# A change to a kernel

A Trainium2 kernel in raw Bass. Each change is traced through the code before it is run; then its result is given, and at the end why.

## The inputs

From the reference program:

~~~python
D_MODEL = 2048
BATCH = 1
SEQ = 512
DEPTH = 1
CHUNK = 64
D_MIX = D_MODEL
D_RWKV = D_MIX // 2
RWKV_HEAD = 64
RWKV_HEADS = D_RWKV // RWKV_HEAD
D_CONV = D_MIX - D_RWKV
CONV_WIDTH = 3
D_IN = 3 * D_RWKV + 3 * D_CONV
LORA_DECAY = 64
LORA_AAA = 64
LORA_GATE = 160
GN_EPS = 64e-5
RMS_EPS = 1e-6
PEER_HEADS = 8
PEER_NKEYS = 128
PEER_EXPERTS = PEER_NKEYS * PEER_NKEYS
PEER_QDIM = 512
PEER_HALF = PEER_QDIM // 2
PEER_TOPK = 16
PEER_BLOCK = 128
kernel_name = "hymba_rwkv7_shortconv_peer_block"
_drawn_inputs = setup_inputs
def setup_inputs(seed: int = 0) -> dict:
    key = jax.random.key(seed)
    ks = jax.random.split(key, 32)
    f32 = jnp.float32
    L, D = DEPTH, D_MODEL
    def nrm(k, shape, scale):
        return jax.random.normal(k, shape, f32) * scale
    x = jax.random.normal(ks[0], (BATCH, SEQ, D), f32)
    norm_mix = 1.0 + nrm(ks[1], (L, D), 0.02)
    w_in = nrm(ks[2], (L, D, D_IN), D ** -0.5)
    mu_rkv = jax.random.uniform(ks[3], (L, 3 * D_RWKV), f32)
    mu_lora = jax.random.uniform(ks[4], (L, 3, D), f32)
    w0 = -3.0 + nrm(ks[5], (L, D_RWKV), 1.0)
    w1 = nrm(ks[6], (L, D, LORA_DECAY), D ** -0.5)
    w2 = nrm(ks[7], (L, LORA_DECAY, D_RWKV), 0.5 * LORA_DECAY ** -0.5)
    a0 = nrm(ks[8], (L, D_RWKV), 0.5)
    a1 = nrm(ks[9], (L, D, LORA_AAA), D ** -0.5)
    a2 = nrm(ks[10], (L, LORA_AAA, D_RWKV), 0.5 * LORA_AAA ** -0.5)
    g1 = nrm(ks[11], (L, D, LORA_GATE), D ** -0.5)
    g2 = nrm(ks[12], (L, LORA_GATE, D_RWKV), LORA_GATE ** -0.5)
    k_k = 0.85 + nrm(ks[13], (L, D_RWKV), 0.05)
    k_a = 1.0 + nrm(ks[14], (L, D_RWKV), 0.05)
    r_k = nrm(ks[15], (L, RWKV_HEADS, RWKV_HEAD), 0.1)
    gn_w = 1.0 + nrm(ks[16], (L, D_RWKV), 0.02)
    gn_b = nrm(ks[17], (L, D_RWKV), 0.02)
    conv_w = nrm(ks[18], (L, CONV_WIDTH, D_CONV), CONV_WIDTH ** -0.5)
    w_out = nrm(ks[19], (L, D_MIX, D), D_MIX ** -0.5)
    norm_ffn = 1.0 + nrm(ks[20], (L, D), 0.02)
    peer_wq = nrm(ks[21], (L, D, PEER_HEADS * PEER_QDIM), D ** -0.5)
    peer_keys = nrm(ks[22], (L, PEER_HEADS, 2, PEER_NKEYS, PEER_HALF), PEER_HALF ** -0.5)
    peer_u = nrm(ks[23], (L, PEER_EXPERTS, D), D ** -0.5)
    peer_v = nrm(ks[24], (L, PEER_EXPERTS, D), 0.05)
    norm_final = 1.0 + nrm(ks[25], (D,), 0.02)
    return {"x": x, "norm_mix": norm_mix, "w_in": w_in, "mu_rkv": mu_rkv, "mu_lora": mu_lora,
            "w0": w0, "w1": w1, "w2": w2, "a0": a0, "a1": a1, "a2": a2, "g1": g1, "g2": g2,
            "k_k": k_k, "k_a": k_a, "r_k": r_k, "gn_w": gn_w, "gn_b": gn_b, "conv_w": conv_w,
            "w_out": w_out, "norm_ffn": norm_ffn, "peer_wq": peer_wq, "peer_keys": peer_keys,
            "peer_u": peer_u, "peer_v": peer_v, "norm_final": norm_final}
def setup_inputs(seed=0):
    import zlib
    import numpy as np
    out = dict(_drawn_inputs(seed))
    spreads = {}
    factors = {'w1': 6.065,
     'w2': 6.091,
     'k_k': 5.28,
     'k_a': 3.438,
     'gn_w': 8.0,
     'gn_b': 8.0,
     'norm_ffn': 8.0,
     'peer_wq': 2.991,
     'peer_keys': 3.007,
     'peer_u': 3.329,
     'peer_v': 2.988,
     'norm_final': 2.724}
    for name, (base, spread) in spreads.items():
        noise = np.random.default_rng([zlib.crc32(name.encode()), seed]).standard_normal(out[name].shape)
        drawn = base * np.exp(spread * noise) if base else spread * noise
        out[name] = __import__('jax').numpy.asarray(drawn.astype(out[name].dtype))
    for name, factor in factors.items():
        out[name] = (out[name] * factor).astype(out[name].dtype)
    return out
~~~

## The kernel

This version passes the check below. Parts that the changes do not touch are left out, as marked.

~~~python
from contextlib import ExitStack
import concourse.bass as bass
from concourse import mybir
F32 = mybir.dt.float32
I32 = mybir.dt.int32
U32 = mybir.dt.uint32
ALU = mybir.AluOpType
ACT = mybir.ActivationFunctionType
AX_X = mybir.AxisListType.X
P = 128
T, D = 512, 2048
SPAN = 256
SPANS = T // SPAN
BLOCKS = SPAN // P
KT = D // P
CHUNK = 64
CHUNKS = SPAN // CHUNK
HALF = 64
D_RWKV = D // 2
PAIRS = D_RWKV // P
CONVS = D_RWKV // P
LEVELS = 6
W_TILES = 6 * PAIRS
LORA_W, LORA_A, LORA_G = 64, 64, 160
LORA = LORA_W + LORA_A + LORA_G
HEADS, HALVES, NKEYS, TOPK = 8, 2, 128, 16
SIDES = HEADS * HALVES
Q_TILES = 2 * SIDES
PICKS = HEADS * TOPK
RMS_EPS, GN_EPS = 1e-6, 64e-5
EXP_M_HALF = 0.6065306597126334
FAR = -3.0e38
GELU_C, GELU_S = 0.044715, 0.7978845608028654
# ... lines 34 to 41 left out
for _name, _n in (("ident", P), ("head_ones", P), ("head_mean", P), ("eye", CHUNK), ("before", CHUNK),
                  ("upto", CHUNK), ("low0", CHUNK), ("up", LEVELS * CHUNK), ("keep", SPAN), ("iota16", TOPK)):
    CON[_name] = (sum(n for _, n in CON.values()), _n)
N_CON = sum(n for _, n in CON.values())
# ... lines 46 to 51 stand in the diff
    def __len__(self):
        return len(self.names)
    def after(self, n, name):
        return n * len(self.names) + self.names.index(name) + 1
# ... lines 56 to 60 left out
NORM1 = Steps("mean_sq", "inv", "scaled")
NORM2 = Steps("sum0", "sum1", "sum2", "sum3", "mean_sq", "inv", "scaled")
PICKED = Steps("shifted", "expert_parts", "row", "row_f", "row_hot", "row_part", "row_expert", "col", "col_f", "col_hot",
               "col_part", "col_expert", "expert", "gate_sum", "gate_inv", "gates")
GELU = Steps("square", "cube", "inner", "half", "coef")
FIN = Steps("mean_sq", "inv", "out")
def scan_order():
    order = []
    for pair in range(CHUNKS // 2):
# ... lines 70 to 75 left out
        for c in both:
            order += [(c, name, 0) for name in ("rhs", "SA", "Y", "dS")]
    return order
# ... lines 79 to 85 stand in the diff
            return ctx.enter_context(nc.sbuf_tensor(name, shape, dt))
        def sem(name):
            return ctx.enter_context(nc.semaphore(name))
# ... lines 89 to 91 left out
        yT = sb("yT", [P, KT, SPAN])
        ring = sb("ring", [P, RING, D])
        gath = sb("gath", [P, GATHERS, D])
        acc = sb("acc", [P, BLOCKS, D])
        h2 = sb("h2", [P, BLOCKS, D])
        S_COLS = 33 * CHUNK * PAIRS
        S = sb("S", [P, S_COLS])
# ... lines 99 to 103 left out
        state = sb("state", [P, 2, PAIRS * CHUNK])
        ssq = sb("ssq", [P, 8])
        rstd = sb("rstd", [P, 8])
        pick_i = sb("pick_i", [P, BLOCKS, PICKS], I32)
        gates = sb("gates", [P, BLOCKS, PICKS])
        dots = sb("dots", [P, BLOCKS, PICKS])
        gel = sb("gel", [P, 2, PICKS])
        p_end = sb("p_end", [P, PAIRS, CHUNKS])
        banks = [ctx.enter_context(nc.psum_tensor(f"bank{i}", [P, 512], F32)) for i in range(8)]
        def v(name, i, n=1):
            return vec[:, VEC[name][0] + i:VEC[name][0] + i + n]
        def c_(name, i=0, n=None):
            o, w = CON[name]
            return con[:, o + i:o + i + (w if n is None else n)]
# ... lines 118 to 123 left out
        R_c, A_c, B_c, K_c, bonus = chan
# ... lines 125 to 138 left out
        B_t, K_t, V_t, L_T, LK_T, X, X_T, W_b, M_b = ([bufs[9 * q + i] for q in range(2)] for i in range(9))
        rhs_b, SA_b, sum_b = bufs[18:21]
        y_c = [wide[0][:, 0:SPAN], wide[1][:, 0:SPAN]]
# ... lines 142 to 155 stand in the diff
            return S[:, t0 - n:t0]
        top_s = take(BLOCKS * SIDES * TOPK).rearrange("p (b s k) -> p b s k", b=BLOCKS, s=SIDES)
        top_i = take(BLOCKS * SIDES * TOPK).bitcast(U32).rearrange("p (b s k) -> p b s k", b=BLOCKS, s=SIDES)
        cand_s = take(BLOCKS * PICKS).rearrange("p (b n) -> p b n", b=BLOCKS)
        cand_i = take(BLOCKS * PICKS).bitcast(U32).rearrange("p (b n) -> p b n", b=BLOCKS)
# ... lines 161 to 167 stand in the diff
        p1 = p0 + 2 * PICKS * TOPK
        top_f = S[:, p1:p1 + SIDES * TOPK]
# ... lines 170 to 172 left out
        e_2 = S[:, p1 + 640:p1 + 640 + PICKS]
        g_e = S[:, p1 + 768:p1 + 768 + PICKS]
# ... lines 175 to 180 stand in the diff
        ring_ready = [sem(f"ring_ready{i}") for i in range(RING)]
        ring_used = sem("ring_used")
        norm_act, norm_dve = sem("norm_act"), sem("norm_dve")
        turned = sem("turned")
        turned_out = sem("turned_out")
        lora_split = sem("lora_split")
        lora_mm, lora_act = sem("lora_mm"), sem("lora_act")
        tile_out = sem("tile_out")
        z_mm, z_act = sem("z_mm"), sem("z_act")
        exp_act = sem("exp_act")
        mix = sem("mix")
# ... lines 192 to 198 stand in the diff
        res_loaded = sem("res_loaded")
        norm2_act, norm2_dve = sem("norm2_act"), sem("norm2_dve")
        turned2, turned2_out = sem("turned2"), sem("turned2_out")
        score_mm, score_out = sem("score_mm"), sem("score_out")
        pick = sem("pick")
        pick_act = sem("pick_act")
        gathered = [sem(f"gathered{i}") for i in range(GATHERS)]
        row_used = sem("row_used")
# ... lines 207 to 212 stand in the diff
        TK_SIDE = 5 * BLOCKS
        TK_HEAD = 6 * BLOCKS
# ... lines 215 to 228 left out
        def side_after(span, side):
            return span * PICK_SPAN + (side + 1) * TK_SIDE + (side // 2) * TK_HEAD
# ... lines 231 to 244 stand in the diff
        block = ctx.enter_context(nc.Block())
        @block.sync
        def _(sp):
# ... lines 248 to 258 stand in the diff
                sp.dma_start(lora_cur, A["lora_in"]).then_inc(lora_loaded, 16)
                for i in range(W_TILES):
                    m, slot, _ = ring_item(span, i)
                    if m >= RING:
                        sp.wait_ge(ring_used, m - RING + 1)
                    sp.dma_start(ring[:, slot, :], A["w_in"][i]).then_inc(ring_ready[slot], 16)
                m, slot, _ = ring_item(span, W_TILES)
                sp.wait_ge(ring_used, m - RING + 1)
                sp.dma_start(ring[:, slot, :], A["g2"]).then_inc(ring_ready[slot], 16)
                for k in range(KT):
                    m, slot, _ = ring_item(span, W_TILES + 1 + k)
                    sp.wait_ge(ring_used, m - RING + 1)
                    sp.dma_start(ring[:, slot, :], A["w_out"][k * P:(k + 1) * P, :]).then_inc(ring_ready[slot], 16)
# ... lines 272 to 291 stand in the diff
            def tile(span, i, item, rhs, n):
                _, slot, ready = ring_item(span, item)
                if i >= 4:
                    pe.wait_ge(*tile_taken(span, i - 4))
                pe.wait_ge(ring_ready[slot], ready)
# ... lines 297 to 300 left out
            def turn(src, sem_in, ready, done):
# ... lines 302 to 309 left out
            def pair_mm(bank, lhsT, rhs, terms=1):
                for h in range(PAIRS):
                    for q in range(2):
                        rows = slice(q * HALF, (q + 1) * HALF)
# ... lines 314 to 317 left out
            for span in range(SPANS):
# ... lines 319 to 362 left out
                for i, (c, name, l) in enumerate(ORDER):
                    q = c % 2
                    n = span * CHUNKS + c
                    ts = slice(c * CHUNK, (c + 1) * CHUNK)
# ... lines 367 to 369 left out
                    def cols(buf):
                        return lambda h, _=0: buf[:, h * CHUNK:(h + 1) * CHUNK]
                    def chn(buf):
                        return lambda h, _=0: buf[:, h, ts]
                    def eye(h, par):
# ... lines 375 to 387 left out
                    elif name == "RB_T":
                        mm = pair_mm(bank, [chn(B_c)], [chn(R_c)])
# ... lines 390 to 396 stand in the diff
                        pe.wait_ge(*scan_done(span, c, "W", l))
                        if l > 1:
                            pe.wait_ge(*scan_done(span, c, "X_T", l - 1))
                        mm = pair_mm(bank, [cols(X_T[q])], [cols(W_b[q])])
                    elif name == "X_T":
                        pe.wait_ge(*scan_done(span, c, "W", l))
# ... lines 403 to 470 left out
                pe.wait_ge(turned2_out, NB8 * (span + 1))
                pe.wait_ge(res_loaded, 16 * 4 * (span + 1))
# ... lines 473 to 475 left out
                        scores(i // 2 - 1)
# ... lines 477 to 482 stand in the diff
                    act.wait_ge(x_loaded, 16 * BLOCKS * (span + 1))
                    if span:
                        act.wait_ge(turned2_out, NB8 * span)
                    act.activation(yT[:, 8 * b:8 * b + 8, :], x_in[:, b, :].rearrange("p (k t) -> p k t", k=8),
                                   ACT.Square, accum_out=ssq[:, b:b + 1]).then_inc(norm_act, 1)
# ... lines 488 to 523 left out
                for i, (c, name, l) in enumerate(ORDER):
# ... lines 525 to 528 left out
                    src = banks[i % 8][:, :]
                    if name == "Y":
                        dst = yT[:, 0:PAIRS, c * CHUNK:(c + 1) * CHUNK]
                        src = src.rearrange("p (h t) -> p h t", h=PAIRS)
                    else:
                        dst = {"B_t": B_t[q], "K_t": K_t[q], "V_t": V_t[q], "W": W_b[q], "rhs": rhs_b, "SA": SA_b}[name]
# ... lines 535 to 540 stand in the diff
                    act.activation(y_sq[h % 2], y_c[h % 2], ACT.Square).then_inc(outn_act, 1)
                    act.wait_ge(var_mm, n + 1)
# ... lines 543 to 549 stand in the diff
                    b, k4 = divmod(n, 4)
                    act.wait_ge(turned2, span * NB8 + n + 1)
                    act.activation(hT_v[:, 4 * k4:4 * k4 + 4, PAD + b * P:PAD + (b + 1) * P],
                                   banks[n][:, :].rearrange("p (k t) -> p k t", k=4), ACT.Copy).then_inc(turned2_out, 1)
                def score_copy(s):
# ... lines 555 to 558 left out
                    act.activation(sc[s % 2], banks[4 + s % 2][:, 0:SPAN].rearrange("p (b n) -> p b n", b=BLOCKS),
                                   ACT.Copy).then_inc(score_out, 1)
                for i in range(Q_TILES):
                    act.wait_ge(ring_used, span * RING_PER_SPAN + W_TILES + 1 + KT + i + 1)
                    if i >= 4:
                        act.wait_ge(score_mm, span * SIDES + (i - 4) // 2 + 1)
                    act.activation(q_T[i % 4], banks[i % 4][:, 0:SPAN], ACT.Copy).then_inc(tile_out, 1)
# ... lines 566 to 586 stand in the diff
                n = [start]
                def step(ins):
                    n[0] += 1
                    ins.then_inc(signal, 1)
# ... lines 591 to 596 stand in the diff
            dve.wait_ge(zeroed, 2)
            for span in range(SPANS):
                step = chain(lora_split, 4 * span)
                dve.wait_ge(lora_loaded, 16 * (span + 1))
                for j, (c0, c1) in enumerate(((0, 64), (64, 128), (128, LORA))):
# ... lines 602 to 607 stand in the diff
                step = chain(norm_dve, span * BLOCKS * len(NORM1))
# ... lines 609 to 615 left out
                for n in range(NB8):
                    b, k4 = divmod(n, 4)
                    dve.wait_ge(turned, span * NB8 + n + 1)
                    gain = v("norm_mix", 4 * k4, 4).unsqueeze(2).to_broadcast([P, 4, P])
# ... lines 620 to 625 stand in the diff
                    if h == 0:
                        dve.wait_ge(lora_mm, 3 * (span + 1))
                    dve.wait_ge(z_act, 2 * n + 1)
# ... lines 629 to 634 stand in the diff
                        dve.wait_ge(*tile_taken(span, 3 * h + j))
# ... lines 636 to 651 stand in the diff
                    step(dve.tensor_tensor(kk, kk_raw, nrm, ALU.mult))
                    step(dve.tensor_tensor(kk_sq, kk, sig_a, ALU.mult))
                    step(dve.tensor_tensor(B_c[:, h, :], kk_sq, e_n, ALU.mult))
# ... lines 655 to 660 stand in the diff
                    n = span * CONVS + t
                    i = 3 * PAIRS + 3 * t
                    bx, bb = (i + 1) % 4, (i + 2) % 4
# ... lines 664 to 713 stand in the diff
                    dve.wait_ge(mean_mm, n + 1)
# ... lines 715 to 718 left out
                    step(dve.tensor_scalar(y_t[2], y_t[1], v("gn_w", h), v("gn_b", h), ALU.mult, ALU.add))
# ... lines 720 to 741 stand in the diff
                    dve.wait_ge(score_out, span * SIDES + s + 1)
                    src = sc[s % 2]
# ... lines 744 to 749 left out
                    for b in range(BLOCKS):
# ... lines 751 to 756 stand in the diff
                    for b in range(BLOCKS):
# ... lines 758 to 766 left out
                    for b in range(BLOCKS):
# ... lines 768 to 773 stand in the diff
                    top = cand_s[:, b, 0:PICKS:TOPK].unsqueeze(2).to_broadcast([P, HEADS, TOPK])
# ... lines 775 to 792 left out
                    dve.wait_ge(pick_act, span * BLOCKS + b + 1)
                    step(dve.tensor_reduce(g_s, kview(g_e), AX_X, ALU.add))
                    step(dve.reciprocal(g_r, g_s))
# ... lines 796 to 863 stand in the diff
                        if table == "peer_u":
                            pool.wait_ge(pick, picked(span, b, "expert"))
                        for k in range(PICKS):
                            slot = rows % GATHERS
# ... lines 868 to 888 left out
    lora = np.concatenate([np.asarray(inp[n], f)[0] for n in ("w1", "a1", "g1")], axis=1)
# ... lines 890 to 899 left out
    head = np.kron(np.eye(2), np.ones((HALF, HALF)))
# ... lines 901 to 925 left out
    A = {n: nc.dram_tensor("in_" + n, a.shape, F32, kind="ExternalInput").ap() for n, a in arrays.items()}
# ... lines 927 to 930 left out
~~~

## The check

Each version is built for the chip and then run in the instruction-level simulator with its race detector on. The run must end, and the outputs must be finite and agree with the reference within bounds. A version can fail by a data race, a semaphore race, a deadlock, NaN or inf, wrong values, a read of memory that it has not written, or a refusal by the build. The simulator fills memory that was never written with NaN and refuses most reads of bytes that still belong to an earlier tile.

## Change 1, to the kernel above

~~~diff
--- before.py
+++ after.py
@@ -46,6 +46,10 @@
 RING = 3
 RING_PER_SPAN = W_TILES + 1 + KT + Q_TILES
 GATHERS = 4
+ROWS_SPAN = BLOCKS * 2 * PICKS
+ROWS = {"lora": 8, "turn": 8, "head": 10, "conv": 9, "scan": 88, "outn": 4, "w_out": 40, "side": 11, "norm2": 8}
+assert ROWS["lora"] + ROWS["turn"] + PAIRS * ROWS["head"] + CONVS * ROWS["conv"] + ROWS["scan"] == ROWS_SPAN // 2
+assert PAIRS * ROWS["outn"] + ROWS["w_out"] + ROWS["norm2"] + SIDES * ROWS["side"] == ROWS_SPAN // 2
 class Steps:
     def __init__(self, *names):
         self.names = list(names)
@@ -79,7 +83,22 @@
 ORDER = scan_order()
 BY_ACT = ("B_t", "K_t", "V_t", "W", "rhs", "SA", "Y")
 ACT_STEPS = [s for s in ORDER if s[1] in BY_ACT]
-DVE_STEPS = [s for s in ORDER if s[1] not in BY_ACT]
+def dve_ops():
+    ops = []
+    for c, name, l in ORDER:
+        if name in BY_ACT:
+            if name == "W" and l < LEVELS - 1:
+                ops.append(("mask", c, "M", l + 1))
+            continue
+        ops.append(("take", c, name, l))
+        if name == "L_T":
+            ops += [("mask", c, "M", 0), ("eye", c, "X_T", 0), ("mask", c, "M", 1)]
+        elif name == "L":
+            ops.append(("eye", c, "L", 0))
+        elif name == "dS":
+            ops.append(("decay", c, "dS", 0))
+    return ops
+DVE_OPS = dve_ops()
 def hymba(nc, A):
     with ExitStack() as ctx:
         def sb(name, shape, dt=F32):
@@ -142,14 +161,14 @@
         y_sq = [wide[2][:, 0:SPAN], wide[3][:, 0:SPAN]]
         y_sd = [wide[4][:, 0:SPAN], wide[5][:, 0:SPAN]]
         y_t = [wide[6 + i][:, 0:SPAN] for i in range(4)]
-        x_res = S[:, 0:BLOCKS * D].rearrange("p (b d) -> p b d", b=BLOCKS)
+        x_mid = S[:, 0:BLOCKS * D].rearrange("p (b d) -> p b d", b=BLOCKS)
         gain_f = S[:, BLOCKS * D:(BLOCKS + 1) * D]
         keys = S[:, (BLOCKS + 1) * D:(BLOCKS + 3) * D].rearrange("p (s k n) -> p s k n", s=SIDES, k=2)
         q0 = (BLOCKS + 3) * D
         q_T = [S[:, q0 + i * SPAN:q0 + (i + 1) * SPAN] for i in range(4)]
         sc = [S[:, q0 + 4 * SPAN + i * SPAN:q0 + 4 * SPAN + (i + 1) * SPAN].rearrange("p (b n) -> p b n", b=BLOCKS)
               for i in range(2)]
-        t0 = 0
+        t0 = q0 + 6 * SPAN
         def take(n):
             nonlocal t0
             t0 += n
@@ -161,7 +180,7 @@
         rest = take(BLOCKS * NKEYS).rearrange("p (b n) -> p b n", b=BLOCKS)
         cand = take(BLOCKS * TOPK * TOPK).rearrange("p (b n) -> p b n", b=BLOCKS)
         cand2 = take(BLOCKS * TOPK * TOPK).rearrange("p (b n) -> p b n", b=BLOCKS)
-        assert t0 <= BLOCKS * D
+        assert t0 <= S_COLS
         p0 = BLOCKS * D
         hot = S[:, p0:p0 + PICKS * TOPK]
         hot_v = S[:, p0 + PICKS * TOPK:p0 + 2 * PICKS * TOPK]
@@ -175,6 +194,8 @@
         g_s = S[:, p1 + 896:p1 + 896 + HEADS]
         g_r = S[:, p1 + 912:p1 + 912 + HEADS]
         assert p1 + 920 <= q0
+        fin_junk = yT[:, 0:KT // 2, :]
+        gain_last = yT[:, KT // 2:KT, :].rearrange("p k t -> p (k t)")
         consts_in = sem("consts_in")
         x_loaded = sem("x_loaded")
         lora_loaded = sem("lora_loaded")
@@ -192,7 +213,7 @@
         sums_mm, sqrt_act = sem("sums_mm"), sem("sqrt_act")
         conv = sem("conv")
         pad_set, pad_saved = sem("pad_set"), sem("pad_saved")
-        scan_mm, scan_act, scan_dve, scan_pool = sem("scan_mm"), sem("scan_act"), sem("scan_dve"), sem("scan_pool")
+        scan_mm, scan_act, scan_dve = sem("scan_mm"), sem("scan_act"), sem("scan_dve")
         mean_mm, var_mm, gate_mm = sem("mean_mm"), sem("var_mm"), sem("gate_mm")
         outn, outn_act = sem("outn"), sem("outn_act")
         wout_mm = sem("wout_mm")
@@ -207,6 +228,7 @@
         gelu, gelu_act = sem("gelu"), sem("gelu_act")
         fin_dve, fin_act = sem("fin_dve"), sem("fin_act")
         fin_gain = sem("fin_gain")
+        acc_set = sem("acc_set")
         stored = sem("stored")
         zeroed = sem("zeroed")
         NB8 = BLOCKS * 4
@@ -231,14 +253,7 @@
         def scan_done(span, c, name, l=0):
             if name in BY_ACT:
                 return scan_act, span * len(ACT_STEPS) + ACT_STEPS.index((c, name, l)) + 1
-            extra = sum(1 for s in DVE_STEPS[:DVE_STEPS.index((c, name, l)) + 1] if s[1] in ("L", "dS"))
-            total = len(DVE_STEPS) + sum(1 for s in DVE_STEPS if s[1] in ("L", "dS"))
-            return scan_dve, span * total + DVE_STEPS.index((c, name, l)) + 1 + extra
-        def pool_done(span, c, l):
-            pair, q = divmod(c, 2)
-            per_pair = 2 * (LEVELS + 1)
-            n = span * (CHUNKS // 2) * per_pair + pair * per_pair
-            return n + (2 * (q + 1) if l == 0 else 4 + 2 * (l - 1) + q + 1)
+            return scan_dve, span * len(DVE_OPS) + max(i for i, o in enumerate(DVE_OPS) if o[1:] == (c, name, l)) + 1
         def ring_item(span, i):
             m = span * RING_PER_SPAN + i
             return m, m % RING, 16 * (m // RING + 1)
@@ -248,11 +263,18 @@
             sp.dma_start(con[:, :], A["consts"]).then_inc(consts_in, 16)
             sp.dma_start(vec[:, :], A["vecs"]).then_inc(consts_in, 16)
             sp.dma_start(w2a2[:, :], A["w2a2"]).then_inc(consts_in, 16)
+            def gain_and_store(span, front):
+                sp.wait_ge(ring_used, front * RING_PER_SPAN + W_TILES + 1 + KT)
+                sp.dma_start(gain_last, A["norm_final"].partition_broadcast(P)).then_inc(fin_gain, 16)
+                for b in range(BLOCKS):
+                    n = span * BLOCKS + b
+                    sp.wait_ge(fin_dve, FIN.after(n, "out"))
+                    sp.dma_start(A["out"][n * P:(n + 1) * P, :], acc[:, b, :]).then_inc(stored, 16)
             for span in range(SPANS):
                 rows = slice(span * SPAN, (span + 1) * SPAN)
                 if span:
                     sp.wait_ge(pick, span * PICK_SPAN)
-                    sp.wait_ge(pick_act, span * BLOCKS)
+                    sp.wait_ge(acc_set, span * BLOCKS)
                 xs = A["x"][rows, :].rearrange("(b p) d -> b p d", p=P)
                 for b in range(BLOCKS):
                     sp.dma_start(x_in[:, b, :], xs[b]).then_inc(x_loaded, 16)
@@ -272,20 +294,16 @@
                     if k == 0:
                         sp.wait_ge(outn, (span + 1) * PAIRS * len(OUTN))
                         for b in range(BLOCKS):
-                            sp.dma_start(x_res[:, b, :], xs[b]).then_inc(res_loaded, 16)
+                            sp.dma_start(x_mid[:, b, :], xs[b]).then_inc(res_loaded, 16)
                         sp.dma_start(gain_f, A["norm_ffn"].partition_broadcast(P)).then_inc(res_loaded, 16)
                         sp.dma_start(keys, A["keys"]).then_inc(res_loaded, 16)
                 for i in range(Q_TILES):
                     m, slot, _ = ring_item(span, W_TILES + 1 + KT + i)
                     sp.wait_ge(ring_used, m - RING + 1)
                     sp.dma_start(ring[:, slot, :], A["wq"][i]).then_inc(ring_ready[slot], 16)
-                sp.wait_ge(row_used, span * BLOCKS * 2 * PICKS + BLOCKS * PICKS)
-                sp.dma_start(h2[:, 1, :], A["norm_final"].partition_broadcast(P)).then_inc(fin_gain, 16)
-                for b in range(BLOCKS):
-                    n = span * BLOCKS + b
-                    sp.wait_ge(fin_dve, FIN.after(n, "out"))
-                    sp.dma_start(A["out"][n * P:(n + 1) * P, :], acc[:, b, :]).then_inc(stored, 16)
-            sp.wait_ge(stored, 16 * SPANS * BLOCKS)
+                if span:
+                    gain_and_store(span - 1, span)
+            gain_and_store(SPANS - 1, SPANS - 1)
         @block.tensor
         def _(pe):
             pe.wait_ge(consts_in, 48)
@@ -390,7 +408,7 @@
                     elif name == "RK_T":
                         mm = pair_mm(bank, [chn(K_c)], [chn(R_c)])
                     elif name == "W":
-                        pe.wait_ge(scan_pool, pool_done(span, c, l))
+                        pe.wait_ge(*scan_done(span, c, "M", l))
                         pe.wait_ge(*scan_done(span, c, "X" if l > 1 else "L", l - 1 if l > 1 else 0))
                         mm = pair_mm(bank, [cols(M_b[q])], [cols(X[q])])
                     elif name == "X":
@@ -477,6 +495,21 @@
                 scores(SIDES - 1)
         @block.scalar
         def _(act):
+            def gelu_tanhs(span):
+                for b in range(BLOCKS):
+                    n = span * BLOCKS + b
+                    act.wait_ge(gelu, GELU.after(n, "inner"))
+                    act.activation(gel[:, 0, :], gel[:, 0, :], ACT.Tanh, scale=GELU_S).then_inc(gelu_act, 1)
+            def final_roots(span):
+                for b in range(BLOCKS):
+                    n = span * BLOCKS + b
+                    act.wait_ge(row_used, span * ROWS_SPAN + (BLOCKS + b + 1) * PICKS)
+                    if b:
+                        act.wait_ge(fin_act, 2 * n)
+                    act.activation(fin_junk, acc[:, b, :].rearrange("p (k t) -> p k t", t=SPAN), ACT.Square,
+                                   accum_out=ssq[:, 4 + b:5 + b]).then_inc(fin_act, 1)
+                    act.wait_ge(fin_dve, FIN.after(n, "mean_sq"))
+                    act.activation(rstd[:, 4 + b:5 + b], ssq[:, 6 + b:7 + b], ACT.Sqrt).then_inc(fin_act, 1)
             act.wait_ge(consts_in, 48)
             for span in range(SPANS):
                 for b in range(BLOCKS):
@@ -535,6 +568,8 @@
                     if i < 4:
                         act.wait_ge(pad_saved, span + 1)
                     act.activation(dst, src, ACT.Copy).then_inc(scan_act, 1)
+                if span:
+                    gelu_tanhs(span - 1)
                 for h in range(PAIRS):
                     n = span * PAIRS + h
                     act.wait_ge(outn, OUTN.after(n, "center"))
@@ -543,7 +578,7 @@
                     act.activation(y_sd[h % 2], banks[2 + h % 2][:, 0:SPAN], ACT.Sqrt, bias=v("eps", 1)).then_inc(outn_act, 1)
                 for b in range(BLOCKS):
                     act.wait_ge(norm2_dve, NORM2.after(span * BLOCKS + b, "sum3"))
-                    act.activation(h2[:, b, :], acc[:, b, :], ACT.Square, accum_out=ssq[:, b:b + 1]).then_inc(norm2_act, 1)
+                    act.activation(h2[:, b, :], x_mid[:, b, :], ACT.Square, accum_out=ssq[:, b:b + 1]).then_inc(norm2_act, 1)
                     act.wait_ge(norm2_dve, NORM2.after(span * BLOCKS + b, "mean_sq"))
                     act.activation(rstd[:, b:b + 1], ssq[:, 2 + b:3 + b], ACT.Sqrt).then_inc(norm2_act, 1)
                 for n in range(NB8):
@@ -566,21 +601,18 @@
                     if i % 2 == 0 and i:
                         score_copy(i // 2 - 1)
                 score_copy(SIDES - 1)
+                if span:
+                    final_roots(span - 1)
                 for b in range(BLOCKS):
                     act.wait_ge(pick, picked(span, b, "shifted"))
                     act.activation(g_e, g_e, ACT.Exp).then_inc(pick_act, 1)
-                for b in range(BLOCKS):
-                    n = span * BLOCKS + b
-                    act.wait_ge(gelu, GELU.after(n, "inner"))
-                    act.activation(gel[:, 0, :], gel[:, 0, :], ACT.Tanh, scale=GELU_S).then_inc(gelu_act, 1)
-                for b in range(BLOCKS):
-                    n = span * BLOCKS + b
-                    act.wait_ge(row_used, span * BLOCKS * 2 * PICKS + (BLOCKS + b + 1) * PICKS)
-                    if b:
-                        act.wait_ge(fin_act, 2 * n)
-                    act.activation(h2[:, 0, :], acc[:, b, :], ACT.Square, accum_out=ssq[:, 4 + b:5 + b]).then_inc(fin_act, 1)
-                    act.wait_ge(fin_dve, FIN.after(n, "mean_sq"))
-                    act.activation(rstd[:, 4 + b:5 + b], ssq[:, 6 + b:7 + b], ACT.Sqrt).then_inc(fin_act, 1)
+                if span:
+                    act.wait_ge(stored, 16 * BLOCKS * span)
+                act.wait_ge(norm2_dve, NORM2.after(span * BLOCKS + BLOCKS - 1, "sum3"))
+                for b in range(BLOCKS):
+                    act.activation(acc[:, b, :], x_mid[:, b, :], ACT.Copy).then_inc(acc_set, 1)
+            gelu_tanhs(SPANS - 1)
+            final_roots(SPANS - 1)
         @block.vector
         def _(dve):
             def chain(signal, start):
@@ -591,6 +623,61 @@
                     dve.wait_ge(signal, n[0])
                 step.count = n
                 return step
+            def by_head(ap):
+                return ap.rearrange("p (h t) -> p h t", h=PAIRS)
+            def each_head(name):
+                return c_(name).unsqueeze(1).to_broadcast([P, PAIRS, CHUNK])
+            def row(r):
+                slot, n = r % GATHERS, r // GATHERS
+                span, r_span = divmod(r, ROWS_SPAN)
+                table, b, k = r_span // (BLOCKS * PICKS), r_span // PICKS % BLOCKS, r_span % PICKS
+                dve.wait_ge(gathered[slot], 16 * (n + 1))
+                if table == 0:
+                    ins = dve.tensor_tensor_reduce(gath[:, slot, :], gath[:, slot, :], h2[:, b, :], 1.0, 0.0,
+                                                   ALU.mult, ALU.add, dots[:, b, k:k + 1])
+                else:
+                    if r_span == BLOCKS * PICKS:
+                        dve.wait_ge(acc_set, BLOCKS * (span + 1))
+                    dve.wait_ge(row_used, r)
+                    ins = dve.scalar_tensor_tensor(out=acc[:, b, :], in0=gath[:, slot, :], scalar=gates[:, b, k:k + 1],
+                                                   in1=acc[:, b, :], op0=ALU.mult, op1=ALU.add)
+                ins.then_inc(row_used, 1)
+            next_row = 0
+            def rows(count):
+                nonlocal next_row
+                for _ in range(count):
+                    row(next_row)
+                    next_row += 1
+            def between(span, count):
+                if span:
+                    rows(count)
+            def rows_over(span, i, n, count):
+                if span:
+                    rows((i + 1) * count // n - i * count // n)
+            def gelus(span):
+                dve.wait_ge(row_used, span * ROWS_SPAN + BLOCKS * PICKS)
+                for b in range(BLOCKS):
+                    n = span * BLOCKS + b
+                    step = chain(gelu, n * len(GELU))
+                    x, g0, g1 = dots[:, b, :], gel[:, 0, :], gel[:, 1, :]
+                    step(dve.tensor_tensor(g0, x, x, ALU.mult))
+                    step(dve.tensor_tensor(g1, g0, x, ALU.mult))
+                    step(dve.scalar_tensor_tensor(out=g0, in0=g1, scalar=GELU_C, in1=x, op0=ALU.mult, op1=ALU.add))
+                    dve.wait_ge(gelu_act, n + 1)
+                    step(dve.scalar_tensor_tensor(out=g1, in0=g0, scalar=1.0, in1=x, op0=ALU.add, op1=ALU.mult))
+                    step(dve.scalar_tensor_tensor(out=gates[:, b, :], in0=g1, scalar=0.5, in1=gates[:, b, :],
+                                                  op0=ALU.mult, op1=ALU.mult))
+            def final(span):
+                for b in range(BLOCKS):
+                    n = span * BLOCKS + b
+                    step = chain(fin_dve, n * len(FIN))
+                    dve.wait_ge(fin_act, 2 * n + 1)
+                    step(dve.tensor_scalar(ssq[:, 6 + b:7 + b], ssq[:, 4 + b:5 + b], 1.0 / D, RMS_EPS, ALU.mult, ALU.add))
+                    dve.wait_ge(fin_act, 2 * n + 2)
+                    step(dve.reciprocal(rstd[:, 6 + b:7 + b], rstd[:, 4 + b:5 + b]))
+                    dve.wait_ge(fin_gain, 16 * (span + 1))
+                    step(dve.scalar_tensor_tensor(out=acc[:, b, :], in0=acc[:, b, :], scalar=rstd[:, 6 + b:7 + b],
+                                                  in1=gain_last, op0=ALU.mult, op1=ALU.mult))
             dve.wait_ge(consts_in, 48)
             dve.memset(state[:, 0, :], 0.0).then_inc(zeroed, 1)
             dve.memset(h_pad[:, :, :], 0.0).then_inc(zeroed, 1)
@@ -602,6 +689,7 @@
                     mu = v("mu_lora", j * KT, KT).unsqueeze(2).to_broadcast([P, KT, c1 - c0])
                     step(dve.tensor_tensor(lora_prev[:, :, c0:c1], lora_cur[:, :, c0:c1], mu, ALU.mult))
                 step(dve.tensor_tensor(lora_cur, lora_cur, lora_prev, ALU.subtract))
+                rows_over(span, 0, 1, ROWS["lora"])
                 if span:
                     dve.wait_ge(ring_used, span * RING_PER_SPAN)
                 dve.tensor_copy(hT_v[:, :, 0:PAD], h_pad[:, :, :]).then_inc(pad_set, 1)
@@ -620,6 +708,7 @@
                     dve.tensor_tensor(hT_v[:, 4 * k4:4 * k4 + 4, PAD + b * P:PAD + (b + 1) * P],
                                       banks[n][:, :].rearrange("p (k t) -> p k t", k=4), gain, ALU.mult)\
                        .then_inc(turned_out, 1)
+                    rows_over(span, n, NB8, ROWS["turn"])
                 step = chain(mix, span * PAIRS * len(MIX))
                 for h in range(PAIRS):
                     n = span * PAIRS + h
@@ -629,6 +718,7 @@
                     step(dve.tensor_scalar(lw, sig_w, -EXP_M_HALF, None, ALU.mult))
                     step(dve.tensor_tensor_scan(lp, c_("keep"), lw, 0.0, ALU.mult, ALU.add))
                     step(dve.tensor_tensor(lm, lp, lw, ALU.subtract))
+                    between(span, 1)
                     outs = (r_s, k_s, yT[:, h, :])
                     for j in range(3):
                         src = raw[h % 2][j]
@@ -636,16 +726,19 @@
                         step(dve.tensor_tensor(diff, src[:, PAD - 1:PAD - 1 + SPAN], src[:, PAD:PAD + SPAN], ALU.subtract))
                         step(dve.scalar_tensor_tensor(out=outs[j], in0=diff, scalar=v("mu_rkv", j * PAIRS + h),
                                                       in1=src[:, PAD:PAD + SPAN], op0=ALU.mult, op1=ALU.add))
+                        between(span, 2)
                     step(dve.tensor_scalar(kk_raw, k_s, v("k_k", h), None, ALU.mult))
                     step(dve.tensor_tensor(kk_sq, kk_raw, kk_raw, ALU.mult))
                     dve.wait_ge(z_act, 2 * n + 2)
                     step(dve.tensor_scalar(a_gain, sig_a, 1.0, v("k_a", h), ALU.subtract, ALU.mult))
                     step(dve.scalar_tensor_tensor(out=k_new, in0=a_gain, scalar=1.0, in1=k_s, op0=ALU.add, op1=ALU.mult))
                     step(dve.scalar_tensor_tensor(out=rk, in0=r_s, scalar=v("r_k", h), in1=k_new, op0=ALU.mult, op1=ALU.mult))
+                    between(span, 1)
                     dve.wait_ge(exp_act, 3 * n + 3)
                     step(dve.tensor_tensor(R_c[:, h, :], r_s, e_p, ALU.mult))
                     step(dve.tensor_tensor(K_c[:, h, :], k_new, e_n, ALU.mult))
                     step(dve.tensor_copy(p_end[:, h, :], e_p[:, CHUNK - 1:SPAN:CHUNK]))
+                    between(span, 1)
                     dve.wait_ge(sqrt_act, n + 1)
                     step(dve.tensor_scalar(nrm, nrm, 1e-12, None, ALU.max))
                     step(dve.reciprocal(nrm, nrm))
@@ -655,6 +748,7 @@
                     step(dve.scalar_tensor_tensor(out=A_c[:, h, :], in0=kk, scalar=-1.0, in1=e_m, op0=ALU.mult, op1=ALU.mult))
                     dve.wait_ge(sums_mm, n + 1)
                     step(dve.tensor_tensor(bonus[:, h, :], banks[6][:, 0:SPAN], yT[:, h, :], ALU.mult))
+                    between(span, ROWS["head"] - 9)
                 assert step.count[0] == (span + 1) * PAIRS * len(MIX)
                 step = chain(conv, span * CONVS * len(CONV))
                 for t in range(CONVS):
@@ -664,50 +758,55 @@
                     dve.wait_ge(*tile_taken(span, i))
                     dve.wait_ge(ring_used, span * RING_PER_SPAN + 3 * PAIRS + 3 * t + 2)
                     step(dve.tensor_tensor(u_c, banks[bx][:, 0:WID], c_raw, ALU.mult))
+                    between(span, 3)
                     step(dve.tensor_scalar(conv_o[0], u_c[:, 0:SPAN], v("conv_w", t), None, ALU.mult))
                     step(dve.scalar_tensor_tensor(out=conv_o[1], in0=u_c[:, 1:1 + SPAN], scalar=v("conv_w", CONVS + t),
                                                   in1=conv_o[0], op0=ALU.mult, op1=ALU.add))
                     step(dve.scalar_tensor_tensor(out=conv_o[2], in0=u_c[:, 2:2 + SPAN], scalar=v("conv_w", 2 * CONVS + t),
                                                   in1=conv_o[1], op0=ALU.mult, op1=ALU.add))
+                    between(span, 3)
                     dve.wait_ge(ring_used, span * RING_PER_SPAN + 3 * PAIRS + 3 * t + 3)
                     step(dve.tensor_tensor(yT[:, PAIRS + t, :], banks[bb][:, PAD:PAD + SPAN], conv_o[2], ALU.mult))
+                    between(span, ROWS["conv"] - 6)
                 dve.tensor_copy(h_pad[:, :, :], hT_v[:, :, SPAN:SPAN + PAD]).then_inc(pad_saved, 1)
                 dve.wait_ge(pad_saved, span + 1)
-                total = len(DVE_STEPS) + sum(1 for s in DVE_STEPS if s[1] in ("L", "dS"))
-                step = chain(scan_dve, span * total)
-                wide_mask = lambda name: c_(name).unsqueeze(1).to_broadcast([P, PAIRS, CHUNK])
-                r3 = lambda ap: ap.rearrange("p (h t) -> p h t", h=PAIRS)
-                for i, (c, name, l) in enumerate(ORDER):
-                    if name in BY_ACT:
-                        continue
+                step = chain(scan_dve, span * len(DVE_OPS))
+                for i, (what, c, name, l) in enumerate(DVE_OPS):
                     q, n = c % 2, span * CHUNKS + c
                     ts = slice(c * CHUNK, (c + 1) * CHUNK)
-                    dve.wait_ge(scan_mm, span * len(ORDER) + i + 1)
-                    src = banks[i % 8][:, :]
-                    if name == "L_T":
-                        if c >= 2:
-                            dve.wait_ge(scan_pool, pool_done(span, c - 2, LEVELS - 1))
-                        step(dve.tensor_tensor(r3(L_T[q]), r3(src), wide_mask("before"), ALU.mult))
+                    if what == "mask":
+                        if l > 1:
+                            dve.wait_ge(scan_mm, span * len(ORDER) + ORDER.index((c, "W", l - 1)) + 1)
+                        mask = c_("up", l * CHUNK, CHUNK).unsqueeze(1).to_broadcast([P, PAIRS, CHUNK])
+                        step(dve.tensor_tensor(by_head(M_b[q]), by_head(L_T[q]), mask, ALU.mult))
+                        continue
+                    if what == "eye":
+                        src, dst = (M_b[q], X_T[q]) if name == "X_T" else (X[q], X[q])
+                        step(dve.tensor_tensor(by_head(dst), by_head(src), each_head("eye"), ALU.add))
+                        continue
+                    if what == "decay":
+                        end = p_end[:, :, c:c + 1].to_broadcast([P, PAIRS, CHUNK])
+                        step(dve.tensor_tensor(by_head(state[:, (n + 1) % 2, :]), by_head(sum_b), end, ALU.mult))
+                        continue
+                    k = ORDER.index((c, name, l))
+                    dve.wait_ge(scan_mm, span * len(ORDER) + k + 1)
+                    src = banks[k % 8][:, :]
+                    if name in ("L_T", "LK_T"):
+                        step(dve.tensor_tensor(by_head((L_T if name == "L_T" else LK_T)[q]), by_head(src),
+                                               each_head("before"), ALU.mult))
                     elif name == "L":
-                        step(dve.tensor_tensor(r3(X[q]), r3(src), wide_mask("low0"), ALU.mult))
-                        step(dve.tensor_tensor(r3(X[q]), r3(X[q]), wide_mask("eye"), ALU.add))
-                    elif name == "LK_T":
-                        step(dve.tensor_tensor(r3(LK_T[q]), r3(src), wide_mask("before"), ALU.mult))
-                    elif name == "RB_T":
-                        step(dve.tensor_tensor(B_c[:, :, ts], r3(src), wide_mask("upto"), ALU.mult))
-                    elif name == "RK_T":
-                        step(dve.tensor_tensor(K_c[:, :, ts], r3(src), wide_mask("upto"), ALU.mult))
-                    elif name == "X":
-                        step(dve.tensor_tensor(X[q], src, X[q], ALU.add))
-                    elif name == "X_T":
-                        if l == 1:
-                            dve.wait_ge(scan_pool, pool_done(span, c, 0))
-                        step(dve.tensor_tensor(X_T[q], src, X_T[q], ALU.add))
+                        step(dve.tensor_tensor(by_head(X[q]), by_head(src), each_head("low0"), ALU.mult))
+                    elif name in ("RB_T", "RK_T"):
+                        step(dve.tensor_tensor((B_c if name == "RB_T" else K_c)[:, :, ts], by_head(src),
+                                               each_head("upto"), ALU.mult))
+                    elif name in ("X", "X_T"):
+                        dst = (X if name == "X" else X_T)[q]
+                        step(dve.tensor_tensor(dst, src, dst, ALU.add))
                     elif name == "dS":
-                        end = p_end[:, :, c:c + 1].to_broadcast([P, PAIRS, CHUNK])
                         step(dve.tensor_tensor(sum_b, src, state[:, n % 2, :], ALU.add))
-                        step(dve.tensor_tensor(r3(state[:, (n + 1) % 2, :]), r3(sum_b), end, ALU.mult))
-                assert step.count[0] == (span + 1) * total
+                    rows_over(span, i, len(DVE_OPS), ROWS["scan"])
+                if span:
+                    gelus(span - 1)
                 step = chain(outn, span * PAIRS * len(OUTN))
                 for h in range(PAIRS):
                     n = span * PAIRS + h
@@ -720,22 +819,23 @@
                     step(dve.tensor_tensor(y_t[3], y_t[2], bonus[:, h, :], ALU.add))
                     dve.wait_ge(gate_mm, n + 1)
                     step(dve.tensor_tensor(yT[:, h, :], y_t[3], banks[4 + h % 2][:, 0:SPAN], ALU.mult))
-                if span:
-                    dve.wait_ge(stored, 16 * BLOCKS * span)
+                    between(span, ROWS["outn"])
+                between(span, ROWS["w_out"])
                 step = chain(norm2_dve, span * BLOCKS * len(NORM2))
                 dve.wait_ge(res_loaded, 16 * 4 * (span + 1))
                 dve.wait_ge(ring_used, span * RING_PER_SPAN + W_TILES + 1 + KT)
                 for b in range(BLOCKS):
                     for n in range(4):
                         cs = slice(n * 512, (n + 1) * 512)
-                        step(dve.tensor_tensor(acc[:, b, cs], banks[4 * b + n][:, :], x_res[:, b, cs], ALU.add))
+                        step(dve.tensor_tensor(x_mid[:, b, cs], banks[4 * b + n][:, :], x_mid[:, b, cs], ALU.add))
                     n = span * 2 * BLOCKS + 2 * b
                     dve.wait_ge(norm2_act, n + 1)
                     step(dve.tensor_scalar(ssq[:, 2 + b:3 + b], ssq[:, b:b + 1], 1.0 / D, RMS_EPS, ALU.mult, ALU.add))
                     dve.wait_ge(norm2_act, n + 2)
                     step(dve.reciprocal(rstd[:, 2 + b:3 + b], rstd[:, b:b + 1]))
-                    step(dve.scalar_tensor_tensor(out=h2[:, b, :], in0=acc[:, b, :], scalar=rstd[:, 2 + b:3 + b],
+                    step(dve.scalar_tensor_tensor(out=h2[:, b, :], in0=x_mid[:, b, :], scalar=rstd[:, 2 + b:3 + b],
                                                   in1=gain_f, op0=ALU.mult, op1=ALU.mult))
+                    between(span, ROWS["norm2"] // BLOCKS)
                 step = chain(pick, span * PICK_SPAN)
                 eights = (slice(0, 8), slice(8, 16))
                 for s in range(SIDES):
@@ -751,6 +851,7 @@
                         step(dve.max_index(top_i[:, b, s, 0:8], top_s[:, b, s, 0:8], src[:, b, :]))
                     for b in range(BLOCKS):
                         step(dve.max_index(top_i[:, b, s, 8:16], top_s[:, b, s, 8:16], rest[:, b, :]))
+                    between(span, ROWS["side"])
                     if s % 2 == 0:
                         continue
                     hs = slice((s // 2) * TOPK, (s // 2) * TOPK + 8), slice((s // 2) * TOPK + 8, (s // 2 + 1) * TOPK)
@@ -768,6 +869,8 @@
                         step(dve.max_index(cand_i[:, b, hs[0]], cand_s[:, b, hs[0]], cand[:, b, :]))
                     for b in range(BLOCKS):
                         step(dve.max_index(cand_i[:, b, hs[1]], cand_s[:, b, hs[1]], cand2[:, b, :]))
+                if span:
+                    final(span - 1)
                 dve.wait_ge(score_mm, span * SIDES + SIDES)
                 kview = lambda ap: ap.rearrange("p (h k) -> p h k", h=HEADS)
                 for b in range(BLOCKS):
@@ -796,68 +899,13 @@
                     step(dve.tensor_tensor(kview(gates[:, b, :]), kview(g_e),
                                            g_r.unsqueeze(2).to_broadcast([P, HEADS, TOPK]), ALU.mult))
                 assert step.count[0] == (span + 1) * PICK_SPAN
-                rows = span * BLOCKS * 2 * PICKS
-                for b in range(BLOCKS):
-                    for k in range(PICKS):
-                        slot, n = rows % GATHERS, rows // GATHERS
-                        dve.wait_ge(gathered[slot], 16 * (n + 1))
-                        dve.tensor_tensor_reduce(gath[:, slot, :], gath[:, slot, :], h2[:, b, :], 1.0, 0.0,
-                                                 ALU.mult, ALU.add, dots[:, b, k:k + 1]).then_inc(row_used, 1)
-                        rows += 1
-                for b in range(BLOCKS):
-                    n = span * BLOCKS + b
-                    step = chain(gelu, n * len(GELU))
-                    if b == 0:
-                        dve.wait_ge(row_used, rows)
-                    x, g0, g1 = dots[:, b, :], gel[:, 0, :], gel[:, 1, :]
-                    step(dve.tensor_tensor(g0, x, x, ALU.mult))
-                    step(dve.tensor_tensor(g1, g0, x, ALU.mult))
-                    step(dve.scalar_tensor_tensor(out=g0, in0=g1, scalar=GELU_C, in1=x, op0=ALU.mult, op1=ALU.add))
-                    dve.wait_ge(gelu_act, n + 1)
-                    step(dve.scalar_tensor_tensor(out=g1, in0=g0, scalar=1.0, in1=x, op0=ALU.add, op1=ALU.mult))
-                    step(dve.scalar_tensor_tensor(out=gates[:, b, :], in0=g1, scalar=0.5, in1=gates[:, b, :],
-                                                  op0=ALU.mult, op1=ALU.mult))
-                for b in range(BLOCKS):
-                    n = span * BLOCKS + b
-                    for k in range(PICKS):
-                        slot, m = rows % GATHERS, rows // GATHERS
-                        dve.wait_ge(gathered[slot], 16 * (m + 1))
-                        dve.wait_ge(row_used, rows)
-                        dve.scalar_tensor_tensor(out=acc[:, b, :], in0=gath[:, slot, :], scalar=gates[:, b, k:k + 1],
-                                                 in1=acc[:, b, :], op0=ALU.mult, op1=ALU.add).then_inc(row_used, 1)
-                        rows += 1
-                    step = chain(fin_dve, n * len(FIN))
-                    dve.wait_ge(fin_act, 2 * n + 1)
-                    step(dve.tensor_scalar(ssq[:, 6 + b:7 + b], ssq[:, 4 + b:5 + b], 1.0 / D, RMS_EPS, ALU.mult, ALU.add))
-                    dve.wait_ge(fin_act, 2 * n + 2)
-                    step(dve.reciprocal(rstd[:, 6 + b:7 + b], rstd[:, 4 + b:5 + b]))
-                    dve.wait_ge(fin_gain, 16 * (span + 1))
-                    step(dve.scalar_tensor_tensor(out=acc[:, b, :], in0=acc[:, b, :], scalar=rstd[:, 6 + b:7 + b],
-                                                  in1=h2[:, 1, :], op0=ALU.mult, op1=ALU.mult))
+            rows(BLOCKS * PICKS)
+            gelus(SPANS - 1)
+            rows(BLOCKS * PICKS)
+            final(SPANS - 1)
         @block.gpsimd
         def _(pool):
-            pool.wait_ge(consts_in, 48)
-            n_pool = 0
             for span in range(SPANS):
-                r3 = lambda ap: ap.rearrange("p (h t) -> p h t", h=PAIRS)
-                for pair in range(CHUNKS // 2):
-                    for l in range(LEVELS):
-                        for q in range(2):
-                            c = 2 * pair + q
-                            mask = c_("up", l * CHUNK, CHUNK).unsqueeze(1).to_broadcast([P, PAIRS, CHUNK])
-                            if l == 0:
-                                pool.wait_ge(*scan_done(span, c, "L_T"))
-                            elif l > 1:
-                                pool.wait_ge(scan_mm, span * len(ORDER) + ORDER.index((c, "W", l - 1)) + 1)
-                            if n_pool:
-                                pool.wait_ge(scan_pool, n_pool)
-                            pool.tensor_tensor(r3(M_b[q]), r3(L_T[q]), mask, ALU.mult).then_inc(scan_pool, 1)
-                            n_pool += 1
-                            if l == 0:
-                                eye = c_("eye").unsqueeze(1).to_broadcast([P, PAIRS, CHUNK])
-                                pool.wait_ge(scan_pool, n_pool)
-                                pool.tensor_tensor(r3(X_T[q]), r3(M_b[q]), eye, ALU.add).then_inc(scan_pool, 1)
-                                n_pool += 1
                 rows = span * BLOCKS * 2 * PICKS
                 for table in ("peer_u", "peer_v"):
                     for b in range(BLOCKS):
~~~

### Trace

1. Hunks, in order.
   - `ROWS` constants with two asserts.
   - `DVE_OPS` replaces `DVE_STEPS`.
   - `x_res` becomes `x_mid`; `t0` starts at `q0 + 6 * SPAN`; bound `S_COLS`.
   - `fin_junk` and `gain_last` are views of `yT`.
   - `scan_pool` goes, `acc_set` comes; `scan_done` is rewritten and `pool_done` dropped.
   - sync: `gain_and_store`, and the `acc_set` wait before `x_in`.
   - tensor: W waits for "M".
   - scalar: `gelu_tanhs`, `final_roots`, x_mid to acc copies.
   - vector: `row`, `rows`, `gelus`, `final`, interleaved calls, the scan loop with masks.
   - gpsimd: masks and its `consts_in` wait removed.

2. Row counts. First half: 8+8+8·10+8·9+88 = 256. Second: 8·4+40+8+16·11 = 256. `ROWS_SPAN` = 2·2·128 = 512, so both asserts hold. Per head: 1+2·3+1+1+(10-9) = 10. Per conv tile: 3+3+3. `rows_over` telescopes to its count: turn gives 1 in each of 8 trips, scan 88. norm2 gives 4 twice. Span 1 consumes rows 0..511, and the tail rows 512..1023.

3. S layout. q0 = 5·2048 = 10240, so the q tiles and `sc` end at 10240+1536 = 11776. The takes are 512+512+256+256+256+512+512 = 2816, ending at 14592; `S_COLS` = 33·64·8 = 16896. `hot` begins at 4096 and p1+920 = 9112, so nothing picks write reaches `x_mid` at 0..4096. Could the moved region still hold live scan or output-norm data? The buffer offsets are left out. It is first written in picks, after DVE waited `ring_used` up to the last w_out item, which follows every output-norm step, so earlier users have finished.

4. Scan masks, chunk 0. `DVE_OPS` yields take L_T, mask M0, eye X_T0, mask M1. Each `step` waits for its own increment, so eye reads M0 before M1 overwrites it. W at level 1 waits `scan_done(c,"M",1)`, which lies after eye X_T0 in the same counter, so X at level 1 also finds X_T written though it has no X_T wait of its own. M2 sits where W1 stands in `ORDER`, and waits `scan_mm` for W1, the reader of M1. The last is M5, at W4. The same WAR condition was used by the removed block.

5. Can the mask wait block DVE against PE? W(l) needs M(l), placed at W(l-1) or at L_T, and X(l-1), an earlier take. Every DVE operation needed by PE items up to W(l) comes earlier in `DVE_OPS`, as far as the printed waits go. No cycle arises.

6. Chunk 2 reuses M_b[0], X_T[0], L_T[0]. Take L_T waits `scan_mm` for its own item; the Trainium skill states that matmuls complete in program order, so every PE read for chunk 0 earlier in `ORDER` has finished. DVE's own mask reads of L_T finished at their step waits, which replaces the removed `scan_pool` wait.

7. `scan_done` takes the maximum index with matching (c, name, l): "L" gives its eye, "dS" its decay, and each op makes one increment. The total per span is `len(DVE_OPS)`, matching `chain(scan_dve, span * len(DVE_OPS))`.

8. Peer_u rows. Row 0 in span 1 waits `gathered[0]` at 16, reads `h2` from span 0 and writes dots. `h2` is next written by ACT's Square after span 1's "sum3". `gelus(0)` has by then waited `row_used` ≥ 256, so all those reads have ended. `gelus` runs after the scan; ACT reaches `gelu_tanhs(0)` after its scan copies, so the Tanh handshake meets.

9. Peer_v rows. Row 256 waits `acc_set` ≥ 2 and `row_used` ≥ 256; later ones chain through `row_used`. In span 0 the ACT copies wait for `norm2_dve` sum3 of block 1 and write `acc` whole. x_mid is overwritten only once new loads start: sync waits `acc_set` ≥ 2 before `x_in` and `lora_cur`, and DVE's first new work waits `lora_loaded`. The location of `x_in` is left out; the old waits on pick and exponent suggest S.

10. Span 1's copies overwrite `acc` after `stored` ≥ 32. Those stores follow fin_dve "out", from `final(0)`, which DVE runs before picks. ACT runs `final_roots(0)` after the score copies, and needs `row_used` 384 and 512; all 512 rows are issued by side 15. DVE's sides need score copies only, already issued. No cycle: ACT roots, DVE final, sync stores, DVE picks, ACT exponent, ACT copies.

11. `yT` views. `fin_junk` [128, 8, 256] matches `acc` rearranged with t=256. Could w_out still read yT? Sync waits `ring_used` for span 1's last w_out; ACT has passed sum3, which follows DVE's identical wait. The second gain DMA follows sync's wait for both "out" values of span 0. ACT's second-span junk write follows `stored`, transitively after the first final's reads. Span 1's front writes yT before any final has begun, and there is no third span.

12. Gates, dots and pick_i. Span 1's gates are written after `final(0)`, so all peer_v rows have ended; pick_i is rewritten after DVE has seen every gather of span 0 through `gathered`. Columns 4..7 of ssq and rstd serve final, and printed norm2 uses 0..3.

13. gpsimd now reads only pick_i and the tables in the printed part, under `pick`, so losing `consts_in` exposes nothing there. Its slot-reuse wait is left out, but rows are still consumed in ascending order with the same `row_used` count.

14. New operands: in-place x_mid adds read one PSUM tensor and SBUF, with exact overlap; the mask operations are SBUF only. Local names `row` and `rows` could shadow names in hidden lines, which no printed line shows.

15. No fault follows from the printed lines. The riskiest new access is the deferred read of `x_mid` into `acc` beside span 1's loads and span 0's stores. It is closed by `sp.wait_ge(acc_set, span * BLOCKS)` and `act.wait_ge(stored, 16 * BLOCKS * span)`. The forecast is a pass, with the residue resting on left-out buffer placement.

Verdict before the run: it passes the check (chance of passing: 82 in 100).

### Result

The version deadlocked.

~~~text
DeadlockException: Deadlock detected!
simulate(): machine quiescent with 52 timeline(s) still parked — deadlock:
  core 0 I-12592: parked on SemWait { wait: SyncWait { sync_type: semaphore, id: 146, ant_name: Some("row_used"), wait_mode: sem_ge_imm, wait_value: Some(256), wait_reg: None }, receive_overhead_ns: 7 }
  core 0 I-16354: parked on SemWait { wait: SyncWait { sync_type: semaphore, id: 146, ant_name: Some("row_used"), wait_mode: sem_ge_imm, wait_value: Some(225), wait_reg: None }, receive_overhead_ns: 8 }
  core 0 I-360: parked on SemWait { wait: SyncWait { sync_type: semaphore, id: 130, ant_name: Some("outn"), wait_mode: sem_ge_imm, wait_value: Some(96), wait_reg: None }, receive_overhead_ns: 0 }
  core 0 I-7791: parked on SemWait { wait: SyncWait { sync_type: semaphore, id: 131, ant_name: Some("outn_act"), wait_mode: sem_ge_imm, wait_value: Some(17), wait_reg: None }, receive_overhead_ns: 29 }
[cut]
~~~

## Trying a fix

I-12592 matches `gelus(0)` on the Vector engine, waiting for `row_used` >= 256; I-16354, wanting 225, is likely the gather of row 228 waiting for its slot. I-360 (`outn` 96) matches sync's span 1 wait; I-7791 is likely downstream. The rest of the message is cut. Before the scan, 8+8+80+72 = 168 rows are issued. The added `rows_over(span, i, len(DVE_OPS), ROWS["scan"])` ends the loop body, but the "mask", "eye" and "decay" branches `continue` past it, losing their shares. A count of 224 means 56 of 88 ran, so the missing 32 stand after the wait that needs them. Every trip must reach the call. Moving it to the loop's top covers all branches with one line. The `ROWS["side"]` call already precedes its `continue`.

~~~diff
--- before.py
+++ after.py
@@ -773,4 +773,5 @@
                 step = chain(scan_dve, span * len(DVE_OPS))
                 for i, (what, c, name, l) in enumerate(DVE_OPS):
+                    rows_over(span, i, len(DVE_OPS), ROWS["scan"])
                     q, n = c % 2, span * CHUNKS + c
                     ts = slice(c * CHUNK, (c + 1) * CHUNK)
@@ -805,5 +806,4 @@
                     elif name == "dS":
                         step(dve.tensor_tensor(sum_b, src, state[:, n % 2, :], ALU.add))
-                    rows_over(span, i, len(DVE_OPS), ROWS["scan"])
                 if span:
                     gelus(span - 1)
~~~

All trips now telescope to 88, so 256 rows precede `gelus(0)` and 512 precede `final(0)`. A row waits only for its gather, whose slot is freed by earlier rows, so the new position closes no cycle. No buffer or scan count changes. The deferred second half of span 1, including `final(0)` and the views of `yT`, has not yet run and may hide a fault in left-out placements; the dropped final wait for `stored` is a smaller risk. A pass is likely. Chance of passing: 86 in 100.

The patched version failed with a semaphore race.

~~~text
SemaphoreRace: The program ends on core 0 but no engine of the core is ordered after these semaphore increments. Wait for each on core 0 before the program ends (a plain Pool drain also waits for Pool's own DMAs):
  semaphore $153 stored: SP (I-467) (incremented it to 48), SP (I-469) (incremented it to 64)
~~~

### A second try, on top of the first

The first fault is gone: the run now reaches the end, and the end check names a fault that the deadlock hid. Each block's store adds 16 to `stored`, so four stores end at 64. The increments to 48 and 64 (I-467, I-469) are span 1's two stores, from `gain_and_store(SPANS - 1, SPANS - 1)`. Span 0's, at 16 and 32, are covered by ACT's `stored` >= 32 wait in span 1. The change deleted `sp.wait_ge(stored, 16 * SPANS * BLOCKS)`, the only wait for 64, and put that call in its place, so no engine is ordered after the last output lands. A repair can supply a wait for the full count. Sync issues the stores and has nothing left to do, so the deleted line belongs after its last call. The message lists no other semaphore.

~~~diff
--- before.py
+++ after.py
@@ -305,4 +305,5 @@
                     gain_and_store(span - 1, span)
             gain_and_store(SPANS - 1, SPANS - 1)
+            sp.wait_ge(stored, 16 * SPANS * BLOCKS)
         @block.tensor
         def _(pe):
~~~

With SPANS = 2 and BLOCKS = 2 the wait asks for 64, exactly what four stores supply, so it can be met and both reported increments are then ordered before the end. Nothing in the kernel's own code waits for sync afterwards, so no cycle can form, and no data moves. The last run ended with no deadlock or data race shown. The remaining risk is a value comparison that may come after this check. Chance of passing: 93 in 100.

The patched version passed the check.

The run confirms both repairs together; the patched version was not run on a chip. The patch cures both faults, and the restored wait follows sync's last store, so it holds back no other instruction of the kernel's own code. "A row waits only for its gather" holds for peer_u rows; peer_v rows also wait `row_used`, the first also `acc_set`. Matching `outn` 96 to span 1 guesses the left-out length of `OUTN`, and the count of 224 rests on the gather's slot wait, which is left out as well.

## Why change 1 failed

Rule, from the code: the shares of `rows_over` are sure to sum to `count` only if it is called for every `i`. The asserts on `ROWS` check the constants, not the calls. Before the change, plain `for k in range(PICKS)` loops, with no `continue`, issued every `peer_u` row, all that the gelu's wait counts in a span, ahead of that wait.

Per chunk, six masks, two eyes and one decay skip the call: 36 entries of `DVE_OPS` over the four chunks of a span. Only later instructions on the same queue could raise the count. A chip would hang too (not run): the Trainium skill's page on hangs names unsatisfiable semaphore waits as a usual cause.

The second rule is the check's: some engine must be ordered after each DMA's increment before the program ends. The deleted wait on `stored` had supplied that for the last stores.

The trace in hindsight. Step 2 went wrong: "`rows_over` telescopes to its count: turn gives 1 in each of 8 trips, scan 88." The turn loop has no early exit, but the scan loop was assumed to reach its last line on every trip. Step 4 listed take L_T, mask M0, eye X_T0, mask M1 for chunk 0, and three of those four visibly skip the call.

The later steps inherited the error. Step 8's "has by then waited `row_used` ≥ 256" treated a wait that is never met as passed. Step 10's "all 512 rows are issued by side 15" and step 2's "Span 1 consumes rows 0..511" are false for the same reason. Step 8's "so the Tanh handshake meets" and step 12's "so all peer_v rows have ended" rest on the same count and fall with it. Step 5 looked for a cycle only between DVE and PE over masks, and did not ask whether the row count needed by `gelus` is ever issued.

The second fault was missed apart from this. Step 1 listed `gain_and_store` but left out that the sync hunk drops the final wait on `stored`. Step 15 leaned on `act.wait_ge(stored, 16 * BLOCKS * span)`, which covers span 0's stores, and no step asked what orders the end of the program after span 1's. Its "No fault follows from the printed lines" is false on both counts.

To carry over. When work is spread over a loop by a telescoping share per index, check that every path through the body, each `continue` included, reaches the call before a wait relies on the full count. When stores move to the end of a queue, check that some engine still waits for their full count before the program ends.
